# A change to a kernel

A Trainium2 kernel in raw Bass. Each change is traced through the code before it is run; then its result is given, and at the end why.

## The inputs

From the reference program:

~~~python
D_MODEL = 1024
BATCH = 1
SEQ = 2048
DEPTH = 1
CHUNK = 64
N_MEM = 256
HEAD_DIM = 64
N_Q_HEADS = 8
N_KV_HEADS = 2
Q_PER_KV = N_Q_HEADS // N_KV_HEADS
WINDOW = 128
WINDOW_CHUNKS = WINDOW // CHUNK
ATTN_WIDTH = N_Q_HEADS * HEAD_DIM
KV_WIDTH = N_KV_HEADS * HEAD_DIM
POOL_WINDOWS = (2, 4, 8, 16)
POOL_GROUPS = len(POOL_WINDOWS)
POOL_WIDTH = D_MODEL // 2
POOL_GROUP_DIM = POOL_WIDTH // POOL_GROUPS
N_X_HEADS = 4
X_HEAD_DIM = D_MODEL // 8
X_WIDTH = N_X_HEADS * X_HEAD_DIM
N_BRANCHES = 3
IN_WIDTH = ATTN_WIDTH + 2 * KV_WIDTH + POOL_WIDTH + X_WIDTH
D_FF = 4 * D_MODEL
EPS = 1e-6
NEG_INF = -1e30
kernel_name = "gated_hybrid_window_pool_memory_block"
_drawn_inputs = setup_inputs
def setup_inputs(seed: int = 0) -> dict:
    key = jax.random.key(seed)
    ks = jax.random.split(key, 20)
    f32 = jnp.float32
    def nrm(k, shape, fan_in):
        return jax.random.normal(k, shape, f32) * (fan_in ** -0.5)
    def gain(k, shape):
        return 1.0 + 0.02 * jax.random.normal(k, shape, f32)
    return {
        "x": jax.random.normal(ks[0], (BATCH, SEQ, D_MODEL), f32),
        "mem": jax.random.normal(ks[1], (BATCH, N_MEM, D_MODEL), f32),
        "norm_mix_g": gain(ks[2], (DEPTH, D_MODEL)),
        "norm_mem_g": gain(ks[3], (DEPTH, D_MODEL)),
        "w_in": nrm(ks[4], (DEPTH, D_MODEL, IN_WIDTH), D_MODEL),
        "attn_sinks": 0.5 * jax.random.normal(ks[5], (DEPTH, N_Q_HEADS), f32),
        "w_pool": nrm(ks[6], (DEPTH, POOL_GROUPS, POOL_GROUP_DIM, POOL_GROUP_DIM), POOL_GROUP_DIM),
        "pool_scale": gain(ks[7], (DEPTH, POOL_WIDTH)),
        "w_mem_kv": nrm(ks[8], (DEPTH, D_MODEL, 2 * X_WIDTH), D_MODEL),
        "w_branch_attn": nrm(ks[9], (DEPTH, ATTN_WIDTH, D_MODEL), ATTN_WIDTH),
        "w_branch_pool": nrm(ks[10], (DEPTH, POOL_WIDTH, D_MODEL), POOL_WIDTH),
        "w_branch_mem": nrm(ks[11], (DEPTH, X_WIDTH, D_MODEL), X_WIDTH),
        "w_gate": nrm(ks[12], (DEPTH, D_MODEL, N_BRANCHES * D_MODEL), D_MODEL),
        "b_gate": 0.02 * jax.random.normal(ks[13], (DEPTH, N_BRANCHES * D_MODEL), f32),
        "w_out": nrm(ks[14], (DEPTH, D_MODEL, D_MODEL), D_MODEL),
        "norm_mlp_g": gain(ks[15], (DEPTH, D_MODEL)),
        "w_up": nrm(ks[16], (DEPTH, D_MODEL, D_FF), D_MODEL),
        "w_down": nrm(ks[17], (DEPTH, D_FF, D_MODEL), D_FF),
        "norm_final_g": gain(ks[18], (D_MODEL,)),
    }
def setup_inputs(seed=0):
    import zlib
    import numpy as np
    out = dict(_drawn_inputs(seed))
    spreads = {}
    factors = {'norm_mix_g': 5.168,
     'norm_mem_g': 8.0,
     'attn_sinks': 8.0,
     'pool_scale': 17.467,
     'b_gate': 8.0,
     'norm_mlp_g': 14.234,
     'norm_final_g': 8.449}
    for name, (base, spread) in spreads.items():
        noise = np.random.default_rng([zlib.crc32(name.encode()), seed]).standard_normal(out[name].shape)
        drawn = base * np.exp(spread * noise) if base else spread * noise
        out[name] = __import__('jax').numpy.asarray(drawn.astype(out[name].dtype))
    for name, factor in factors.items():
        out[name] = (out[name] * factor).astype(out[name].dtype)
    return out
~~~

## The kernel

This version passes the check below. Parts that the changes do not touch are left out, as marked.

~~~python
import concourse.bass as bass
from concourse import mybir
from concourse.alu_op_type import AluOpType as ALU
F32 = mybir.dt.float32
F32R = mybir.dt.float32r
ACT = mybir.ActivationFunctionType
AX_X = mybir.AxisListType.X
P = 128
D = 1024
KT = D // P
SEQ = 2048
TB = 512
NBLK = SEQ // TB
# ... lines 14 to 21 left out
GROUPS = 4
POOL_WINDOWS = (2, 4, 8, 16)
PAD = 16
# ... lines 25 to 41 left out
MEM_AT = 13
# ... lines 43 to 117 left out
def orders():
    w, tiles = [], []
    for b in range(NBLK):
# ... lines 121 to 128 left out
    for j in range(4):
        w.append((2, NBLK - 1, j))
        tiles += [(2, NBLK - 1, j, z) for z in range(2)]
# ... lines 132 to 141 left out
def build(nc, a, out):
# ... lines 143 to 164 left out
    inv_cnt = sb("inv_cnt", [P, GROUPS, PAD])
# ... lines 166 to 199 left out
    PM_MIX, PM_MLP, PM_MEM, PM_BG, PM_PS = 0, 8, 16, 24, 48
# ... lines 201 to 207 left out
    pos = there("pos", [P, PAD], 178)
# ... lines 209 to 238 left out
    head = there("head", [P, GROUPS, PAD], 125)
# ... lines 240 to 244 left out
    u_pads = [there(f"u_pad{i}", [P, GROUPS, PAD + TB], kb) for i, kb in enumerate((188, 144))]
    win_sums = [there(f"win_sum{i}", [P, GROUPS, PAD + TB], kb) for i, kb in enumerate((196.25, 152.25))]
    win_tmps = [there(f"win_tmp{i}", [P, PAD + TB], kb) for i, kb in enumerate((125.5, 160.5))]
# ... lines 248 to 255 left out
    wp_hi = there("wp_hi", [P, GROUPS, P], 188, F32R)
    wp_lo = there("wp_lo", [P, GROUPS, P], 190, F32R)
    wp_st = there("wp_st", [P, GROUPS, P], 192)
# ... lines 259 to 291 left out
    u_ld = sem("u_ld")
# ... lines 293 to 328 left out
    win = sem("win")
    pooled = sem("pooled")
# ... lines 331 to 344 left out
    mrg_st = [[sem(f"mrg_st{b}{j}") for j in range(4)] for b in range(NBLK)]
# ... lines 346 to 517 left out
    with block:
        @block.sync
        def _(sp):
# ... lines 521 to 596 left out
            def load_pool_branch(u):
                if u >= 2:
                    sp.wait_ge(f_done, u - 1)
                sp.dma_start(b_st[u % 2][:], w_poolb[:, u % GROUPS, u // GROUPS * TB:(u // GROUPS + 1) * TB]).then_inc(b_ld[u % 2], 16)
            def store_fused(u):
                sp.wait_ge(f_rdy, u + 1)
                g, h = u % GROUPS, u // GROUPS
# ... lines 604 to 776 left out
            def load_u(b):
                lead = PAD if b else 0
                sp.dma_start(pooling(b)[0][:, :, PAD - lead:], proj_v[:, T_U:T_U + 4, b * TB - lead:(b + 1) * TB]).then_inc(u_ld, 16)
# ... lines 780 to 785 left out
                for part, tile in enumerate((w_hi[:, i % WS], w_lo[i % WS][:])):
                    sp.dma_start(tile.bitcast(F32).rearrange("p k n -> p (k n)"), parts_d[part, e[0], e[2]]).then_inc(w_ld[i % WS], 16)
            def load_gates(k):
                if k >= len(WEIGHTS):
                    return
                r, b, j = WEIGHTS[k]
                if k >= GS:
                    done = WEIGHTS[k - GS] + (1,)
                    if done[0] == 1:
                        sp.wait_ge(*taken(done))
                    else:
                        sp.wait_ge(sum_rdy, ADD_AT[done] + 1)
                else:
                    sp.wait_ge(prod, PROD * (IN_END - 1) + (5, 6, 6, PROD)[k])
                t = T_GATE + 8 * r + 2 * j
                sp.dma_start(temp[:, k % GS], proj_v[:, t:t + 2, columns(b)]).then_inc(g_ld[k % GS], 16)
            def mixer_fetch():
                sp.wait_ge(mk_done, VISITS)
                load_att(0)
            def memory_fetch():
                sp.wait_ge(s_lo_done, ALL_IN)
                sp.dma_start(q_mem[:], proj_v[:, T_QM:T_QM + 4, columns(0)]).then_inc(qm_ld, 16)
                sp.wait_ge(mk_kept, 16 * (VISITS // 2))
                sp.dma_start(mem_k[:], mk_d[:, 0:4, :]).then_inc(qm_ld, 16)
                for h in range(2):
                    sp.dma_start(mem_v[:, :, h * PC:(h + 1) * PC], mk_d[:, 4 + 2 * h:6 + 2 * h, :]).then_inc(qm_ld, 16)
            def mixers():
                load_gates(3)
                load_u(1)
                for i in range(3, len(WEIGHTS)):
                    e = WEIGHTS[i]
                    if e == (2, NBLK - 1, 3):
                        out_fetch()
                    load_weight(i)
                    if e in W_AT and W_AT[e] >= GS:
                        load_gates(W_AT[e])
                    if e == (0, 0, 0):
                        for s in range(4):
                            sp.wait_ge(up_st[s], 16 * IN_END)
                    if e[0] == 0 and e[2] == 3 and e[1] + 1 < NBLK:
                        sp.wait_ge(pv_done, 4 * (e[1] + 1))
                        load_att(e[1] + 1)
                    if e == (0, NBLK - 1, 3):
                        sp.wait_ge(pv_done, 4 * NBLK)
                        for j in (0, 2):
                            sp.wait_ge(mrg_st[2][j], 16)
                        load_piece(IN_END)
                        load_slot(OUT_JOB, 0)
                        load_slot(OUT_JOB, 1)
                    if e[0] == 1 and e[1] and e[2] == 0 and e[1] + 1 < NBLK:
                        sp.wait_ge(pooled, e[1] + 1)
                        load_u(e[1] + 1)
                    if e[0] == 1 and e[1] and e[2] == 1:
                        sp.wait_ge(ms_done, 4 * e[1])
                        sp.dma_start(q_mem[:], proj_v[:, T_QM:T_QM + 4, columns(e[1])]).then_inc(qm_ld, 16)
            def out_fetch():
                sp.wait_ge(mv_done, 4 * NBLK)
                load_piece(IN_END + 1)
                load_slot(OUT_JOB, 2)
            def out_rest():
                for j in range(4):
                    sp.wait_ge(mrg_st[2][j], 16)
                load_slot(OUT_JOB, 3)
                load_slot(OUT_JOB, 4)
                for s in (5, 6):
                    sp.wait_ge(r_lo_done, PROD * OUT_JOB + s - 4)
                    load_slot(OUT_JOB, s)
                sp.wait_ge(r_lo_done, PROD * OUT_JOB + 5)
                load_rows(IN_END)
                sp.wait_ge(s_lo_done, PROD * IN_END + 6)
                load_rows(IN_END + 1)
            def head_piece():
                for n in range(2):
                    load_piece(n)
                sp.wait_ge(s_lo_done, PROD)
                load_piece(2)
                store_tile(0, 1, C11, 0, 0)
                store_tile(0, 2, C21, 1, 0)
                sp.wait_ge(tq_rdy, 4)
                load_rows(1)
                store_tile(0, 3, C12, 0, 1)
                store_tile(0, 0, C22, 1, 1)
            head_piece()
            jobs(1, IN_END)
            mixers()
            out_rest()
            jobs(IN_END, NQT)
            for k, i in enumerate((1, 0)):
                sp.wait_ge(fin_rdy, N_DOWN + 2 * k)
                sp.dma_start(out_v[N_DOWN - 1][:, i], g_out[:, i]).then_inc(row_st[row_slot(NQT - 1)], 16)
            for s in range(2):
                sp.wait_ge(row_st[s], 16 * (row_stores(NQT, s) + (1 if s == row_slot(NQT - 1) else 0)))
        @block.scalar
        def _(act):
            def op(*args, **kw):
                return nc.scalar.activation(*args, **kw)
            def row_sums(p):
                for t in (2 * p, 2 * p + 1):
                    act.wait_ge(x_ld[t], 16)
                    if t:
                        act.wait_ge(sums, t)
# ... lines 887 to 938 left out
            def take_p1(n):
                act.wait_ge(prod, PROD * n + A11 + 1)
                if n == IN_END:
                    act.wait_ge(mrg_st[NBLK - 1][0], 16)
# ... lines 943 to 1004 left out
            def pool_rows_high():
                act.wait_ge(misc_done, 2)
                for g in range(GROUPS):
# ... lines 1008 to 1047 left out
            def jobs(lo, hi):
                for n in range(lo, hi):
# ... lines 1050 to 1071 left out
                    if more:
                        s_split(n + 1, 0)
                    if first and n != OUT_END:
                        r_split(j, 5)
                        r_split(j, 6)
                    if last and early(j + 1) > 1:
                        r_split(j + 1, 1)
                    if more:
                        s_split(n + 1, 1)
                    if last and early(j + 1) > 2:
                        r_split(j + 1, 2)
                    if n != OUT_END:
                        norm_tiles(n - 1)
                    if more:
                        s_split(n + 1, 2)
                    if last and early(j + 1) == 1:
                        r_split(j + 1, 1)
                    if last and early(j + 1) > 3:
                        r_split(j + 1, 3)
                    if 0 <= n - MEM_VISIT < VISITS // 2:
                        visit_high(2 * (n - MEM_VISIT) + 1)
                    if n == IN_END - 1:
                        act.wait_ge(prod, PROD * n + 3)
                        pool_parts(0)
                    finish(n, C22, 1)
                    if n == OUT_END:
                        row_squares(n - 1)
                    if more:
                        s_split(n + 1, 3)
                    finish(n, C11, 2)
                    if more:
                        s_split(n + 1, 4)
                    if last and early(j + 1) == 1:
                        r_split(j + 1, 2)
                    finish(n, C21, 3)
                    if n == OUT_END:
                        norm_tiles(n - 1)
                    if n == FUSE_AT - 1:
                        pool_rows_high()
                    if 0 <= n - FUSE_AT < FUSED:
                        pool_branch_high(n - FUSE_AT)
                    if 1 <= n - FUSE_AT <= FUSED:
                        take_fused(n - FUSE_AT - 1)
                    if 0 <= n - SPLIT_AT < PARTS:
                        branch_high(n - SPLIT_AT)
                    if n == MEM_SPLIT:
                        memory_high()
# ... lines 1119 to 1129 stand in the diff
                act.wait_ge(nb_rdy, k + 1)
                for h in range(NQ):
                    op(scores[:, h, :], scores[:, h, :], ACT.Exp, scale=ATT_SCALE, bias=nb_[:, h:h + 1],
                       accum_out=den_[:, h:h + 1])
                op(es[:], sn[:], ACT.Exp).then_inc(ex_done, 1)
            def take_probs(k):
                for f in range(2):
                    act.wait_ge(tr_done, 2 * k + f + 1)
                    last = op(pt[:, f * HALF:(f + 1) * HALF, :].rearrange("p h n -> p (h n)"), ps[:, ATT + 2 + f, :], ACT.Copy)
                last.then_inc(pt_rdy, 1)
            def y0_high(k):
                act.wait_ge(pv_done, k + 1)
                op(y0_tile(y0_hi, k % 4), by_chunk(ps[:, ATT + 3, :]), ACT.Copy, scale=0.5).then_inc(y0_hi_done, 1)
            def y2_high(k):
                act.wait_ge(mv_done, k + 1)
                j = k % 4
                op(y2_hi[:, j, :], ps[:, ATT + 2, :], ACT.Copy, scale=0.5).then_inc(y2_hi_done, 1)
            def mem_values_high():
                act.wait_ge(qm_ld, 64)
                for s in range(4):
                    act.wait_ge(up_st[s], 16 * IN_END)
                for t in range(MT):
                    last = op(mem_v_hi[t][:], mem_v[:, t, :], ACT.Copy)
                last.then_inc(mvh_rdy, 1)
            def mem_exps(k):
                act.wait_ge(mnb_rdy, k + 1)
                for t in range(TT):
                    last = op(m_scores[:, t, :], ps[:, ATT + t // 2, (t % 2) * NMEM:(t % 2 + 1) * NMEM],
                              ACT.Exp, scale=MEM_SCALE, bias=nb[:, t:t + 1], accum_out=den[:, t:t + 1])
                last.then_inc(mex_done, 1)
            def mem_step(b, j):
                k = 4 * b + j
                if k:
# ... lines 1163 to 1168 stand in the diff
            def mixers():
                for b in range(NBLK):
                    for z in range(2):
                        e = ("v", b, z)
                        act.wait_ge(tile_done, TILE[e] + 1)
                        op(v_tm[:, 4 * z:4 * z + 4, :].rearrange("p t n -> p (t n)"), ring(e), ACT.Copy).then_inc(bank_of(e), 1)
                    if b:
                        y2_high(4 * b - 1)
                    k = TT * b
                    att_exps(k)
                    if b == 0:
                        take_probs(0)
                        att_exps(1)
                        y0_high(0)
                        att_exps(2)
                        take_probs(1)
                        y0_high(1)
                        att_exps(3)
                        take_probs(2)
                        y0_high(2)
                        mem_exps(0)
                        take_probs(3)
                        y0_high(3)
                        mem_values_high()
                    for i in range(TT if b else 0):
                        take_probs(k + i)
                        if i + 1 < TT:
                            att_exps(k + i + 1)
                        y0_high(k + i)
# ... lines 1198 to 1204 stand in the diff
                for p in range(3):
                    row_sums(p)
                top_high(0)
                row_sums(3)
                top_high(1)
                head_s_split((0, 0))
                head_s_split((0, 1))
                top_high(2)
                top_high(3)
                act.wait_ge(par_rdy, 1)
                low_quarters(2)
                low_quarters(3)
                head_s_split((1, 0))
                head_s_split((1, 1))
                for s in (4, 6, 2, 1):
                    r_split(0, s)
                s_split(1, 0)
                r_split(0, 3)
                head_evict(C11)
                head_evict(C21)
                head_evict(C12)
                s_split(1, 1)
                s_split(1, 2)
                head_evict(C22)
                op(flag[:, 2:3], m_half[:, 2:3], ACT.Copy).then_inc(ev_act, 1)
                op(flag[:, 4:5], m_half[:, 2:3], ACT.Copy).then_inc(c11_rdy, 1)
                for i in range(3, 6):
                    s_split(1, i)
                r_split(0, 5)
            head_piece()
            jobs(1, IN_END)
            mixers()
            first_parts(OUT_JOB)
            jobs(IN_END, NQT)
            last_squares()
        @block.vector
        def _(dve):
            v = nc.vector
            steps = [0]
            def chained(ins):
                ins.then_inc(d, 1)
                steps[0] += 1
                dve.wait_ge(d, steps[0])
            dve.wait_ge(setup, 2)
            chained(v.tensor_scalar(dist[CHUNK:P, :], dist[CHUNK:P, :], -float(CHUNK), None, ALU.add))
            for g, w in enumerate(POOL_WINDOWS):
                last = v.tensor_scalar(inv_cnt[:, g, :], pos[:], float(w), None, ALU.min)
            chained(last)
            v.reciprocal(inv_cnt[:], inv_cnt[:])
            chained(v.scalar_tensor_tensor(out=bias[:, 0, :], in0=dist[:], scalar=-1.0, in1=dist[:], op0=ALU.mult, op1=ALU.max))
            chained(v.tensor_copy(dist[:], bias[:, 0, :]))
            for c in range(4):
                for r in range(2):
                    rows_ = slice(r * CHUNK, (r + 1) * CHUNK)
                    last = v.tensor_scalar(bias[rows_, c, :], dist[rows_, :], -SLOPES[2 * c + r] / ATT_SCALE, None, ALU.mult)
# ... lines 1260 to 1262 left out
            v.tensor_scalar(half_bg[:], par[:, PM_BG:PM_BG + 24], 0.5, None, ALU.mult)
            v.tensor_scalar(par[:, 0:24], par[:, 0:24], float(D) ** 0.5, None, ALU.mult)
            last = v.tensor_scalar(par[:, PM_PS:PM_PS + 4], par[:, PM_PS:PM_PS + 4], 0.5, None, ALU.mult)
            chained(last)
            v.tensor_copy(flag[:, 0:1], m_half[:, 0:1]).then_inc(par_rdy, 1)
            def gain(g0, h):
                return par[:, g0 + 4 * h:g0 + 4 * h + 4].rearrange("p (k o) -> p k o", o=1).broadcast_to([P, 4, P])
# ... lines 1270 to 1276 left out
            chained(v.tensor_scalar(sink8[:], sink[:], 1.0 / ATT_SCALE, None, ALU.mult))
            def take_quarter(p, h, i):
                dve.wait_ge(xtr_done, turned(p, h, i))
                v.tensor_tensor(x_quarter(h, i)[:, :, p * P:(p + 1) * P],
                                ps[:, turned_bank(p, h, i), :].rearrange("p (k n) -> p k n", n=P),
                                gain(PM_MIX, h), ALU.mult).then_inc(q_rdy, 1)
# ... lines 1283 to 1286 left out
            def top_low(p, i):
# ... lines 1288 to 1290 left out
                v.tensor_tensor(lo_[:, :, c], x_quarter(0, i)[:, :, c], hi_[:, :, c].bitcast(F32), ALU.subtract)\
                    .then_inc(top_lo, 1)
            def head_s_low(q):
                half, m = q
                dve.wait_ge(s_hi_done, HEAD_S[q])
                v.tensor_tensor(s_lo[:, HEAD_RING[q]], quarter(0, half, m), s_hi[:, HEAD_RING[q]].bitcast(F32), ALU.subtract)\
                    .then_inc(s_lo_done, 1 if q == (1, 1) else 2)
            def slot_sum(s):
                if s == 2:
                    dve.wait_ge(*taken_out(3, 0, 1))
                    ins = v.tensor_tensor(res_raw[:, 2], b12_raw[:], b11_raw[:], ALU.subtract)
                elif s == 1:
# ... lines 1303 to 1305 left out
                    ins = v.tensor_tensor(t1_raw[:], res_raw[:, 5], res_raw[:, 2], ALU.subtract)
                elif s == 3:
                    dve.wait_ge(top_lo, 8)
                    ins = v.tensor_tensor(b12_raw[:], res_raw[:, 5], b12_raw[:], ALU.subtract)
                else:
                    dve.wait_ge(tq_rdy, 3)
                    dve.wait_ge(r_lo_done, HEAD_AT[6])
                    ins = v.tensor_tensor(res_raw[:, 5], b21_raw[:], t1_raw[:], ALU.subtract)
                ins.then_inc(tq_rdy, 1)
            def head_low(s):
# ... lines 1316 to 1320 left out
                v.tensor_tensor(res_lo[:, s], r_src(0, s), res_hi[:, s].bitcast(F32), ALU.subtract)\
                    .then_inc(r_lo_done, 2 if s == 5 else 1)
            def s_low(n, i):
                dve.wait_ge(s_hi_done, PROD * n + i + 1)
                slot = ring_slot(n, i)
                v.tensor_tensor(s_lo[:, slot], s_src(n, i), s_hi[:, slot].bitcast(F32), ALU.subtract).then_inc(s_lo_done, 1)
            def r_low(j, s):
                dve.wait_ge(r_hi_done, PROD * j + s + 1)
                if j == OUT_JOB and s >= 4:
                    dve.wait_ge(sum_rdy, ADD_AT[2, NBLK - 1, (0, 2, 3)[s - 4], 1] + 1)
                v.tensor_tensor(res_lo[:, s], r_src(j, s), res_hi[:, s].bitcast(F32), ALU.subtract).then_inc(r_lo_done, 1)
            def r_low_part(j, half):
                k = slice(2 * half, 2 * half + 2)
                if half == 0:
                    dve.wait_ge(r_hi_done, PROD * (j + 1))
                    if j == OUT_JOB:
                        dve.wait_ge(sum_rdy, ADD_AT[2, NBLK - 1, 3, 1] + 1)
                v.tensor_tensor(res_lo[:, 6, k, :], r_src(j, 6)[:, k, :], res_hi[:, 6, k, :].bitcast(F32), ALU.subtract)\
                    .then_inc(r_half if half == 0 else r_lo_done, 1)
            def s_sums(n, which):
# ... lines 1341 to 1348 left out
                elif which == S3:
                    ins = v.tensor_tensor(a21, a11, a21, ALU.subtract)
                elif which == S2:
                    dve.wait_ge(*sums_of(n, 1))
                    dve.wait_ge(s_lo_done, PROD * n)
                    ins = v.tensor_tensor(s2, s1, a11, ALU.subtract)
                else:
                    dve.wait_ge(s_lo_done, PROD * n + S2 + 1)
                    ins = v.tensor_tensor(s2, a12, s2, ALU.subtract)
# ... lines 1358 to 1363 left out
            def take_u2(n):
                dve.wait_ge(prod, PROD * n + S2 + 1)
                dve.wait_ge(ev_act, n + 1)
                if n == IN_END:
                    dve.wait_ge(mrg_st[NBLK - 1][1], 16)
# ... lines 1369 to 1403 left out
            def final_tiles(n):
                dve.wait_ge(rs_pow, normed(n) + 1)
                for i in range(2):
                    t = rows_of(n)[:, i, :]
                    last = v.scalar_tensor_tensor(out=t, in0=t, scalar=rrs[:, i:i + 1], in1=g_fin[:],
                                                  op0=ALU.mult, op1=ALU.mult)
                last.then_inc(fin_rdy, 1)
            def last_rows():
# ... lines 1412 to 1415 left out
                def with_g(i, h):
                    v.tensor_tensor(g_out[:, i, h * TB:(h + 1) * TB], row_part(i, h), g_fin[:, h * TB:(h + 1) * TB], ALU.mult)\
# ... lines 1418 to 1430 left out
                dve.wait_ge(row_add, done + 3)
                with_g(1, 0)
                variance(1, 3)
                dve.wait_ge(prod, PROD * n + S4 + 1)
                v.tensor_tensor(row_part(0, 1), row_part(0, 1), acc(n, S4), ALU.add).then_inc(row_add, 1)
                dve.wait_ge(row_add, done + 4)
                with_g(0, 1)
                variance(0, 4)
                dve.wait_ge(with_gain, 4)
                dve.wait_ge(rs_pow, k + 2)
                v.tensor_scalar(g_out[:, 0, TB:D], g_out[:, 0, TB:D], rrs[:, 0:1], None, ALU.mult).then_inc(fin_rdy, 1)
            def take_ht(n, r):
                if not hosts(n):
                    return
                k = across(n)
                dve.wait_ge(xt_rdy, 2 * k + r + 1)
                if n == IN_END and r == 0:
                    for m in (2, 3):
                        dve.wait_ge(mrg_st[NBLK - 1][m], 16)
                if k:
                    dve.wait_ge(ht_st[r], 16 * k)
                if summed(n):
                    dve.wait_ge(hs_done, 4 * summed(n))
                    if r:
                        dve.wait_ge(hs_st, 64 * summed(n))
                g0 = PM_MLP if out_job(n) else PM_MEM if n == MEM_AT else PM_MIX
                for h in range(2):
                    last = v.tensor_tensor(ht[:, r, 4 * h:4 * h + 4, :],
                                           ps[:, 6 + h, :].rearrange("p (k n) -> p k n", n=P), gain(g0, h), ALU.mult)
                last.then_inc(ht_done, 1)
            def pool_rows_low():
                dve.wait_ge(wp_hi_done, GROUPS)
                for g in range(GROUPS):
                    last = v.scalar_tensor_tensor(out=wp_lo[:, g, :], in0=ps[:, 6, g * P:(g + 1) * P],
                                                  scalar=par[:, PM_PS + g:PM_PS + g + 1], in1=wp_hi[:, g, :].bitcast(F32),
                                                  op0=ALU.mult, op1=ALU.subtract)
                last.then_inc(wp_rdy, 1)
            def fused_low(u):
                dve.wait_ge(f_hi_done, u + 1)
                v.tensor_tensor(f_lo[:], ps[:, 6 + u % 2, :], f_hi[:].bitcast(F32), ALU.subtract).then_inc(f_rdy, 1)
            def branch_low(i):
                dve.wait_ge(part_hi_done, i + 1)
                v.tensor_tensor(br_lo[:], br_st[:], br_hi[:].bitcast(F32), ALU.subtract).then_inc(part_lo_done, 1)
            def pool_branch_low(u):
                dve.wait_ge(b_hi_done, u + 1)
                v.tensor_tensor(b_lo[u % 2][:], b_st[u % 2][:], b_hi[u % 2][:].bitcast(F32), ALU.subtract).then_inc(b_lo_done, 1)
            def pool_mean_of(b, g0, g1):
# ... lines 1478 to 1487 stand in the diff
                if b == 0:
                    chained(v.tensor_tensor(head[:], win_sum[:, :, PAD:2 * PAD], inv_cnt[:], ALU.mult))
                for g, w in enumerate(POOL_WINDOWS):
                    last = v.scalar_tensor_tensor(out=win_sum[:, g, PAD:], in0=win_sum[:, g, PAD:], scalar=1.0 / w,
                                                  in1=u_pad[:, g, PAD:], op0=ALU.mult, op1=ALU.subtract)
# ... lines 1493 to 1499 stand in the diff
            def visit_low(u):
                dve.wait_ge(part_hi_done, PARTS + u + 1)
                v.tensor_tensor(mk_lo[u % 2][:], mk_st[u % 2][:], mk_hi[u % 2][:].bitcast(F32), ALU.subtract).then_inc(part_lo_done, 1)
            def jobs(lo, hi):
                for n in range(lo, hi):
                    j, first, last, more = job_of(n), starts(n), turns(n), n + 1 < hi
                    if first and early(j) < 4 and n != OUT_END:
                        r_low(j, 3)
                    if first and (j == OUT_JOB or n > lo and early(j) == 4):
                        r_low(j, 4)
                    if 0 <= n - MEM_VISIT < VISITS // 2:
                        visit_low(2 * (n - MEM_VISIT))
                    if n == OUT_END:
                        take_u2(n)
                    s_low(n, 6)
                    if more:
                        s_sums(n + 1, S2)
                    if n == OUT_END + 2:
                        take_ht(n - 3, 1)
                    elif n not in (OUT_END, OUT_END + 1):
                        take_ht(n - 2, 1)
                    if first and not (j == OUT_JOB or n == OUT_END or n > lo and early(j) == 4):
                        r_low(j, 4)
                    if n != OUT_END:
                        take_u2(n)
                    if last:
                        r_low(j + 1, 0)
                    if n == LAST_DOWN + 1:
                        dve.wait_ge(late_ld, 48)
                        chained(v.tensor_scalar(g_fin[:], g_fin[:], float(D) ** 0.5, None, ALU.mult))
                    if first and n != OUT_END:
                        r_low(j, 5)
                        r_low_part(j, 0)
                    if more and not first:
                        s_low(n + 1, 0)
                    if has_norm(n - 1) and n != OUT_END:
                        row_var(n - 1)
                    if last and early(j + 1) > 1:
                        r_low(j + 1, 1)
                    if is_final(n - 1):
                        final_tiles(n - 1)
                    if last and early(j + 1) > 2:
                        r_low(j + 1, 2)
                    if n == IN_END - 1:
                        pool_low(0)
                        v.tensor_copy(bias0[:, :, CHUNK:], bias[:, :, CHUNK:])
                        chained(v.memset(bias0[:, :, 0:CHUNK], -FAR))
# ... lines 1547 to 1610 left out
            def att_max(k):
# ... lines 1612 to 1619 left out
                    chained(with_bias(bias, 0, 2))
                else:
                    with_bias(bias0, 0, 1)
                    chained(with_bias(bias, 1, 1))
                chained(v.tensor_reduce(mx[:], scores[:], AX_X, ALU.max))
                chained(v.tensor_tensor(mx2[:], mx[:], sink8[:], ALU.max))
                chained(v.tensor_scalar(nb_[:], mx2[:], -ATT_SCALE, None, ALU.mult))
                v.tensor_tensor(sn[:], sink[:], nb_[:], ALU.add).then_inc(nb_rdy, 1)
            def att_scale(k):
                scores, es, den_ = scores_of[k % 2], ess[k % 2], dens[k % 2]
                dve.wait_ge(ex_done, k + 1)
                chained(v.tensor_tensor(den2[:], den_[:], es[:], ALU.add))
                chained(v.reciprocal(rd[:], den2[:]))
                v.tensor_tensor(scores[:], scores[:], per_row(rd, NQ, WIN_KEYS), ALU.mult).then_inc(p_rdy, 1)
            def y0_low(b, i):
                dve.wait_ge(y0_hi_done, 4 * b + i + 1)
                for c in range(2):
                    cs = slice(i * P + c * CHUNK, i * P + (c + 1) * CHUNK)
                    last = v.scalar_tensor_tensor(
                        out=y0_lo[:, :, cs], in0=by_chunk(ps[:, ATT + 3, :])[:, c], scalar=0.5,
                        in1=y0_hi[:, :, cs].bitcast(F32), op0=ALU.mult, op1=ALU.subtract)
                last.then_inc(y0_done, 1)
            def y2_low(k):
                j = k % 4
                dve.wait_ge(y2_hi_done, k + 1)
                v.scalar_tensor_tensor(out=y2_lo[:, j, :], in0=ps[:, ATT + 2, :], scalar=0.5,
                                       in1=y2_hi[:, j, :].bitcast(F32),
                                       op0=ALU.mult, op1=ALU.subtract).then_inc(y2_done, 1)
            def mem_values_low():
                dve.wait_ge(mvh_rdy, 1)
                for t in range(MT):
                    last = v.tensor_tensor(mem_v_lo[:, t, :], mem_v[:, t, :], mem_v_hi[t][:].bitcast(F32), ALU.subtract)
                last.then_inc(mvl_rdy, 1)
            def mpt_low(k):
                for t in (1, 0):
                    dve.wait_ge(mpt_rdy, MT * k + 2 - t)
                    last = v.tensor_tensor(m_pt_lo[:, t, :], ps[:, ATT + 2 + t, :], m_pt_hi[:, t, :].bitcast(F32), ALU.subtract)
                last.then_inc(mpl_rdy, 1)
            def mem_max(b, j):
                dve.wait_ge(ms_done, 4 * b + j + 1)
                chained(v.tensor_reduce(mx[:, 0:NXH], ps[:, ATT:ATT + 2, :].rearrange("p a (h n) -> p (a h) n", h=2),
                                        AX_X, ALU.max))
                v.tensor_scalar(nb[:, 0:NXH], mx[:, 0:NXH], -MEM_SCALE, None, ALU.mult).then_inc(mnb_rdy, 1)
            def mem_scale(b, j):
                dve.wait_ge(mex_done, 4 * b + j + 1)
                chained(v.reciprocal(rd[:, 0:TT], den[:, 0:TT]))
                for f in range(2):
# ... lines 1667 to 1674 stand in the diff
            def gated(e, z):
                r, b, j = e
                t, k = e + (z,), W_AT[e]
                dve.wait_ge(tile_done, TILE[t] + 1)
                dve.wait_ge(g_ld[k % GS], 16 * (k // GS + 1))
                if r == 1 and z == 0:
                    if b == 0 and j == 1:
                        for s in range(4):
                            dve.wait_ge(up_st[s], 16 * IN_END)
                    if b >= 2:
                        dve.wait_ge(mrg_st[b - 2][j], 16)
                to = resid[b % 2][j][:, z, :] if r == 1 else temp[:, k % GS, z, :]
                v.scalar_tensor_tensor(out=to, in0=temp[:, k % GS, z, :], scalar=1.0, in1=ring(t),
                                       op0=ALU.add, op1=ALU.mult).then_inc(bank_of(t), 1)
            def first_local():
                att_max(0)
                gated((1, 0, 0), 0)
                gated((1, 0, 0), 1)
                att_scale(0)
                att_max(1)
                gated((1, 0, 1), 0)
                att_max(2)
                att_scale(1)
                y0_low(0, 0)
                gated((1, 0, 1), 1)
                gated((1, 0, 2), 0)
                att_scale(2)
                att_max(3)
                gated((1, 0, 2), 1)
                y0_low(0, 1)
                gated((1, 0, 3), 0)
                att_scale(3)
                mem_max(0, 0)
                y0_low(0, 2)
                gated((1, 0, 3), 1)
                mem_scale(0, 0)
                y0_low(0, 3)
                mem_values_low()
            def local(b):
                k = TT * b
                att_max(k)
                y2_low(k - 1)
                for i in range(TT):
                    p, q = step_pieces(b, i)
                    if i:
                        y0_low(b, i - 1)
                        att_scale(k + i)
                    gated(p, 0)
                    gated(p, 1)
                    if i == 0:
                        att_scale(k)
                    if i + 1 < TT:
                        att_max(k + i + 1)
                    else:
                        mem_max(b, 0)
                    gated(q, 0)
                    if i == TT - 1:
                        y0_low(b, i)
                    gated(q, 1)
            def mem_step(b, j):
                e, ahead = (0, b, j), b + 1 < NBLK
                if j:
                    mpt_low(4 * b + j - 1)
                    mem_max(b, j)
                elif b:
# ... lines 1740 to 1751 stand in the diff
                        pool_mean_of(b + 1, 3, 4)
                    mpt_low(4 * b + 3)
            def mixers():
                for b in range(NBLK):
                    if b:
                        local(b)
                    else:
                        first_local()
# ... lines 1760 to 1766 stand in the diff
                s_sums(IN_END, S3)
                s_sums(IN_END, S2)
                last = [(j, z) for j in range(4) for z in range(2)]
                for j, z in last:
                    gated((2, NBLK - 1, j), z)
                    if (j, z) == (0, 0):
                        s_low(IN_END, 0)
                        s_low(IN_END, 1)
                    elif (j, z) == (0, 1):
                        s_low(IN_END, 2)
                        s_sums(IN_END, S4)
                        s_low(IN_END, 3)
                    elif (j, z) == (1, 0):
                        r_low(OUT_JOB, 0)
                    elif (j, z) == (1, 1):
                        s_low(IN_END, 4)
                        s_low(IN_END, 5)
                    elif (j, z) == (2, 0):
                        r_low(OUT_JOB, 1)
                    elif (j, z) == (2, 1):
                        r_low(OUT_JOB, 2)
            def head_piece():
                take_quarters(0)
                take_quarters(1)
                top_low(0, 0)
                take_quarters(2)
                top_low(1, 0)
                head_s_low((0, 0))
                top_low(2, 0)
                take_quarter(3, 0, 0)
                top_low(0, 1)
                top_low(3, 0)
                take_quarter(3, 0, 1)
                head_s_low((0, 1))
                for p in range(1, 4):
                    top_low(p, 1)
                slot_sum(2)
                head_s_low((1, 0))
                head_s_low((1, 1))
                slot_sum(1)
                head_low(4)
                slot_sum(3)
                head_low(6)
                head_low(2)
                head_low(1)
                s_sums(1, S1)
# ... lines 1813 to 1833 left out
        def _(pool):
# ... lines 1835 to 1839 left out
            g_.iota(pos[:], [[1, PAD]], base=1, channel_multiplier=0, allow_small_or_imprecise_dtypes=True)
# ... lines 1841 to 1844 left out
            def row_scales(p):
# ... lines 1846 to 1851 left out
                for t in (2 * p, 2 * p + 1):
                    g_.tensor_scalar(diag[:, t, :], ident[:], srs[:, t:t + 1], None, ALU.mult).then_inc(diag_rdy, 1)
            for p in range(4):
                row_scales(p)
            def s_sums(n, which):
# ... lines 1857 to 1867 left out
                elif which == S3:
                    ins = g_.tensor_tensor(a21, a11, a21, ALU.subtract)
                elif which == S2:
# ... lines 1871 to 1873 left out
                    ins = g_.tensor_tensor(s2, s1, a11, ALU.subtract)
                else:
                    pool.wait_ge(s_lo_done, PROD * n + S2 + 1)
                    ins = g_.tensor_tensor(s2, a12, s2, ALU.subtract)
# ... lines 1878 to 1883 left out
            def h_sums(n, which):
# ... lines 1885 to 1888 left out
                if which == 1:
# ... lines 1890 to 1894 left out
                    ins = g_.tensor_tensor(h_sum[1], b12, b11, ALU.subtract)
                elif which == 3:
                    ins = g_.tensor_tensor(h_sum[3], b22, b12, ALU.subtract)
                elif which == 2:
                    pool.wait_ge(hs_done, k + 1)
                    ins = g_.tensor_tensor(h_sum[2], b22, h_sum[1], ALU.subtract)
                else:
                    pool.wait_ge(hs_done, k + 3)
                    ins = g_.tensor_tensor(h_sum[4], b21, h_sum[2], ALU.subtract)
# ... lines 1904 to 1917 left out
            def weight_rows(u):
                i, b = u // NBLK, u % NBLK
# ... lines 1920 to 1929 left out
            def weight_sums(u):
                i, b = u // NBLK, u % NBLK
                b11, b12, b21, b22 = tin[:, 0, 0:TB], tin[:, 0, TB:D], tin[:, 1, 0:TB], tin[:, 1, TB:D]
                pool.wait_ge(t_ld, 32 * u + 32)
                g_.tensor_tensor(b11, b12, b11, ALU.subtract).then_inc(t_sum, 1)
                g_.tensor_tensor(b12, b22, b12, ALU.subtract).then_inc(t_sum, 1)
                pool.wait_ge(t_sum, 4 * u + 1)
                g_.tensor_tensor(b22, b22, b11, ALU.subtract).then_inc(t_sum, 1)
                pool.wait_ge(t_sum, 4 * u + 3)
                g_.tensor_tensor(b21, b21, b22, ALU.subtract).then_inc(t_sum, 1)
# ... lines 1940 to 1942 left out
            def windows(b):
                u_pad, win_sum, win_tmp = pooling(b)
# ... lines 1945 to 1948 left out
                for g in range(GROUPS):
                    cur = u_pad[:, g, :]
                    for s in range(g + 1):
                        dst = win_sum[:, g, :] if (g - s) % 2 == 0 else win_tmp[:]
# ... lines 1953 to 1955 left out
                        g_.tensor_tensor(dst[:, first:], cur[:, first:], cur[:, first - sh:PAD + TB - sh], ALU.add)\
# ... lines 1957 to 1959 left out
            def jobs(lo, hi):
                for n in range(lo, hi):
# ... lines 1962 to 1982 left out
                    if n == POOL_AHEAD:
                        pool.wait_ge(mk_done, VISITS)
                        pool.wait_ge(mk_kept, 16 * (VISITS // 2))
                        g_.memset(u_pads[0][:, :, 0:PAD], 0.0).then_inc(pad_rdy, 1)
# ... lines 1987 to 2001 left out
            def mixers():
                for b in range(NBLK):
# ... lines 2004 to 2006 left out
                    if b + 1 < NBLK:
# ... lines 2008 to 2010 left out
                for j in range(4):
                    add_gated(2, NBLK - 1, j)
# ... lines 2013 to 2019 left out
        def _(pe):
# ... lines 2021 to 2141 left out
            def pool_rows_across():
                pe.wait_ge(late_ld, 16)
                pe.wait_ge(ht_done, 2 * across(IN_END))
                for g in range(GROUPS):
                    last = transpose(ps[:, 6, g * P:(g + 1) * P], wp_st[:, g, :])
                last.then_inc(misc_done, 1)
            def fuse_pool(u):
# ... lines 2149 to 2153 left out
                g = u % GROUPS
# ... lines 2155 to 2319 left out
            def mixers():
                pe.wait_ge(pad_rdy, 2)
                pe.wait_ge(ev_dve, POSTS * (IN_END - 1) + U3)
                for b in range(NBLK):
# ... lines 2324 to 2343 left out
                branch_part((2, NBLK - 1, 0), 0, (0, 3))
                mem_values(NBLK - 1, 3)
                branch_part((2, NBLK - 1, 0), 1, (0, 3))
                for z in range(2):
                    branch_part((2, NBLK - 1, 0), z, (3, 4))
                for j in range(1, 4):
                    for z in range(2):
                        branch((2, NBLK - 1, j), z)
# ... lines 2352 to 2371 left out
~~~

## The check

Each version is built for the chip and then run in the instruction-level simulator with its race detector on. The run must end, and the outputs must be finite and agree with the reference within bounds. A version can fail by a data race, a semaphore race, a deadlock, NaN or inf, wrong values, a read of memory that it has not written, or a refusal by the build. The simulator fills memory that was never written with NaN and refuses most reads of bytes that still belong to an earlier tile.

## Change 1, to the kernel above

~~~diff
--- before.py
+++ after.py
@@ -1119,11 +1119,11 @@
                     if more:
                         s_split(n + 1, 5)
                 finish(hi - 1, C12, 4)
-            def pool_parts(b):
-                act.wait_ge(pooled, b + 1)
+            def pool_parts(b, g0=0, g1=GROUPS):
                 if b:
                     act.wait_ge(tile_done, TILE[1, b - 1, 3, 1] + 1)
-                for g in range(GROUPS):
+                for g in range(g0, g1):
+                    act.wait_ge(pooled, GROUPS * b + g + 1)
                     op(y1_hi[:, g, :], pooling(b)[1][:, g, PAD:], ACT.Copy).then_inc(pooled_hi, 1)
             def att_exps(k):
                 scores, nb_, sn, es, den_ = (t[k % 2] for t in (scores_of, nbs, sns, ess, dens))
@@ -1163,6 +1163,8 @@
                     mem_exps(k)
                 if j:
                     y2_high(k - 1)
+                if j == 3 and b + 1 < NBLK:
+                    pool_parts(b + 1, 0, 3)
                 for t in (1, 0):
                     act.wait_ge(mt_done, 2 * k + 2 - t)
                     op(m_pt_hi[:, t, :], ps[:, ATT + 2 + t, :], ACT.Copy).then_inc(mpt_rdy, 1)
@@ -1198,7 +1200,7 @@
                     for j in range(4):
                         mem_step(b, j)
                     if b + 1 < NBLK:
-                        pool_parts(b + 1)
+                        pool_parts(b + 1, 3, 4)
                 s_split(IN_END, 0)
                 y2_high(4 * NBLK - 1)
             def head_piece():
@@ -1478,10 +1480,8 @@
                 u_pad, win_sum, _ = pooling(b)
                 dve.wait_ge(win, 10 * (b + 1))
                 for g in range(g0, g1):
-                    last = v.scalar_tensor_tensor(out=win_sum[:, g, PAD:], in0=win_sum[:, g, PAD:], scalar=1.0 / POOL_WINDOWS[g],
-                                                  in1=u_pad[:, g, PAD:], op0=ALU.mult, op1=ALU.subtract)
-                if g1 == GROUPS:
-                    last.then_inc(pooled, 1)
+                    v.scalar_tensor_tensor(out=win_sum[:, g, PAD:], in0=win_sum[:, g, PAD:], scalar=1.0 / POOL_WINDOWS[g],
+                                           in1=u_pad[:, g, PAD:], op0=ALU.mult, op1=ALU.subtract).then_inc(pooled, 1)
             def pool_mean(b):
                 u_pad, win_sum, _ = pooling(b)
                 dve.wait_ge(win, 10 * (b + 1))
@@ -1493,7 +1493,7 @@
                 if b == 0:
                     chained(last)
                     last = v.tensor_tensor(win_sum[:, :, PAD:2 * PAD], head[:], u_pad[:, :, PAD:2 * PAD], ALU.subtract)
-                last.then_inc(pooled, 1)
+                last.then_inc(pooled, GROUPS)
             def memory_low():
                 dve.wait_ge(m_hi_done, 1)
                 v.tensor_tensor(m_lo[:], m_raw[:], m_hi[:].bitcast(F32), ALU.subtract).then_inc(m_lo_done, 1)
@@ -1667,8 +1667,8 @@
                     half = m_scores[:, 2 * f:2 * f + 2, :]
                     v.tensor_tensor(half, half, rd[:, 2 * f:2 * f + 2].rearrange("p (h o) -> p h o", o=1)
                                     .broadcast_to([P, 2, NMEM]), ALU.mult).then_inc(mp_rdy, 1)
-            def pool_low(b):
-                for g in range(GROUPS):
+            def pool_low(b, g0=0, g1=GROUPS):
+                for g in range(g0, g1):
                     dve.wait_ge(pooled_hi, 4 * b + g + 1)
                     v.tensor_tensor(y1_lo[:, g, :], pooling(b)[1][:, g, PAD:], y1_hi[:, g, :].bitcast(F32),
                                     ALU.subtract).then_inc(pooled_lo, 1)
@@ -1740,12 +1740,14 @@
                     mem_scale(b, j)
                 if j == 2 and ahead:
                     pool_mean_of(b + 1, 0, 1)
-                gated(e, 0)
                 if j == 3 and ahead:
                     pool_mean_of(b + 1, 1, 3)
+                gated(e, 0)
                 if j:
                     mem_scale(b, j)
                     y2_low(4 * b + j - 1)
+                if j == 3 and ahead:
+                    pool_low(b + 1, 0, 3)
                 gated(e, 1)
                 if j == 3:
                     if ahead:
@@ -1760,7 +1762,7 @@
                     for j in range(4):
                         mem_step(b, j)
                     if b + 1 < NBLK:
-                        pool_low(b + 1)
+                        pool_low(b + 1, 3, 4)
                 y2_low(4 * NBLK - 1)
                 dve.wait_ge(mrg_st[2][3], 16)
                 s_sums(IN_END, S1)
~~~

### Trace

1. The diff, hunk by hunk.
   - ACT `pool_parts(b, g0, g1)`: one wait `pooled >= GROUPS*b+g+1` per group. It touches `pooled`, `y1_hi[:, g]`, `win_sum`, `pooled_hi`.
   - ACT `mem_step`: at `j == 3`, `pool_parts(b + 1, 0, 3)` stands before the `m_pt_hi` copies.
   - ACT `mixers`: only group 3 remains after the steps.
   - DVE `pool_mean_of`: every group increments `pooled` by 1, where one increment per block stood before.
   - DVE `pool_mean`: the last op increments `pooled` by `GROUPS`.
   - DVE `pool_low`: range `g0..g1`; `y1_lo`, `pooled_lo`.
   - DVE `mem_step`: means of groups 1 and 2 move ahead of `gated(e, 0)`; `pool_low(b + 1, 0, 3)` stands before `gated(e, 1)`.
   - DVE `mixers`: `pool_low(b + 1, 3, 4)`.

2. Counts of `pooled`. Block 0: `last.then_inc(pooled, GROUPS)` gives 4. Block 1: group 0 at `mem_step(0, 2)` gives 5, groups 1 and 2 at `mem_step(0, 3)` give 6 and 7, group 3 gives 8. Block 3 ends at 16. ACT waits for 1..4 in block 0, 5..8 in block 1 and 13..16 in block 3. Each wait names the increment of its own group, and all increments come from the DVE. The ACT side agrees.

3. Does the new ACT wait close a cycle with the DVE? For b=0, j=3, k=3, ACT runs `mem_exps(3)`, `y2_high(2)`, then waits for `pooled` 5, 6, 7. DVE runs `mpt_low(2)`, `mem_max(0,3)`, the means of groups 1 and 2, `gated(e, 0)`, `mem_scale`, `y2_low(2)`, then `pool_low(1, 0, 3)`. `mem_exps(3)` needs `mnb_rdy` 4 from `mem_max`, which stands ahead. `mem_scale` needs `mex_done` 4, which ACT issues before `pool_parts`. `y2_low(2)` needs `y2_hi_done` 3, also ahead. `pool_low` needs `pooled_hi` 5..7, from copies needing only `pooled` 5..7 and `tile_done`. The ACT wait on `mt_done` comes after and is fed through `mem_scale`. No cycle on the printed lines.

4. Does the moved mean wait for something later? Its wait is `dve.wait_ge(win, 10 * (b + 1))`, so `win >= 20` for block 1. The same count is already required by `pool_mean_of(1, 0, 1)` at j=2. The move adds no dependency.

5. Are `y1_hi` and `y1_lo` overwritten too early? `pool_parts(1)` first waits `tile_done >= TILE[1, 0, 3, 1] + 1`, the last tile of branch 1 of block 0, which reads them. PE matmuls finish in program order, and that tile precedes the mem steps whose `gated((0, 0, j))` consume later tiles. The DVE write of `y1_lo` follows `pooled_hi`, which ACT raises after that wait. The second call `pool_parts(1, 3, 4)` repeats the wait. Closed. The `pooled_hi` order is groups 0, 1, 2, 3, counts 5..8, as `pool_low` expects with `4 * b + g + 1`.

6. Operands. `win_sum[:, g, PAD:]` is 512 fp32 in SBUF, read by ACT and DVE, outputs unchanged. No shape changed and no new buffer exists. The removed `if g1 == GROUPS` leaves the increment on each instruction itself, so ACT sees completion of that group.

7. Who else waits on `pooled`? SP does, in `mixers`, and the diff has no hunk there:
   `if e[0] == 1 and e[1] and e[2] == 0 and e[1] + 1 < NBLK: sp.wait_ge(pooled, e[1] + 1); load_u(e[1] + 1)`.
   Before, at e=(1,1,0), the wait for 2 meant that blocks 0 and 1 had both been averaged. Now 4 is present after block 0, during `jobs`, so the wait for 2 holds at once. At e=(1,2,0) the wait for 3 also holds from block 0, where it formerly meant block 2. Both guards have lost their meaning.

8. What do they guard? `load_u(2)` writes `pooling(2)[0]`, all four groups, 528 columns. The body of `pooling` is left out. Two pads exist, `u_pads` at 188 and 144. `load_u(1)` is issued at the head of SP `mixers` with no wait on `pooled`, which suggests, but does not show, that block 1 uses another pad than block 0. The old guard on `load_u(2)` demanded block 1's means, and that on `load_u(3)` block 2's: the discipline of one pad reused by blocks 1, 2 and 3, with the 188 pad for block 0 alone. With strict alternation the guard would have been one block stricter than required. The printed waits favour the shared pad but do not prove it.

9. Does another wait order `load_u(2)` after block 1's readers under the shared pad? The readers are Pool `windows(1)`, reading `cur = u_pad[:, g, :]`, and DVE `pool_mean_of(1, ...)` at `mem_step(0, 2)` and `mem_step(0, 3)`, reading `in1=u_pad[:, g, PAD:]`; group 3's mean comes near the end of `mem_step(0, 3)`. SP before e=(1,1,0) waits for `up_st`, for `pv_done >= 4` at (0,0,3), for a freed weight slot and for a gate slot. `pv_done` 4 comes from attention of block 0, before the mem steps. `load_weight` and `load_gates` run ahead of use by a ring depth (`WS`, `GS`), so they vouch only for pieces several entries earlier, not for the end of `mem_step(0, 3)`. `ms_done >= 4` stands at (1,1,1), after this load. Nothing printed orders the DMA write after the DVE read of group 3. The DMA runs on its own queues, and the Trainium skill gives only semaphores as ordering.

10. Under alternation instead, is `load_u(3)` safe? It would write block 1's pad. At (0,1,3) SP waits `pv_done >= 8`, which follows `att_scale(7)`, itself behind block 1's means on the DVE and behind its `chained` waits. That case would be mostly ordered, so the verdict leans on step 8. A side question is `u_ld`: `load_u(1)` and `load_u(2)` may now both be in flight while Pool waits for block 1's count. The Trainium skill warns that two DMAs sharing a semaphore can fill each other's count. Whether Pool has passed its wait by then lies in omitted lines.

11. Weighing. Ranks: first, `load_u(2)` overwriting the pad that block 1's means still read, since the SP thresholds stayed at one count per block while `pooled` now counts four; second, the possible mixing of `u_ld` counts; deadlock and operand faults close in steps 3 to 6. The forecast is a data race on the pad between the SP DMA and the block 1 readers, with a pass possible only if `pooling` alternates and the rest of the order holds.

Verdict before the run: it fails with a data race (chance of passing: 10 in 100).

### Result

The version failed with a data race.

~~~text
RaceCondition: Single-core race (core 0)
READ(u_pad1_142) without proper synchronization with prior op WRITE(u_pad1_142) that updates u_ld to 48, but this READ only waited on u_ld >= 32. The prior op is SDMA packets on HWDGE queue of SP (qSPDynamicHW) engines 0,1,2,3,4,5,6,7,8,9,10,11,12,13,14,15 (#373 on engine 0).
Prior Instruction I-894 :  SP DMACopy wait:S[pooled]>=2 out=[dt.float32@u_pad1_142_set:[[2112, 128], [528, 4], [1, 528]]] in=[dt.float32@proj_d_set+1573872:[[2048, 128], [262144, 4], [1, 528]]] queue=qSPDynamicHW mode=Copy oob_is_err=True cce_op=AluOpType.bypass single_packet=False ant_dge_precooked=True  update:S[u_ld]+=16
Current Instruction I-8412 : DVE TensorScalarPtr wait:S[win]>=20 out=[dt.float32@win_sum1_144_set+16:[[2112, 128], [1, 512]]] in=[dt.float32@win_sum1_144_set+16:[[2112, 128], [1, 512]], 0.5, dt.float32@u_pad1_142_set+16:[[2112, 128], [1, 512]]] op0=AluOpType.mult reverse0=False op1=AluOpType.subtract reverse1=False apply_transpose=False is_tensor_scalar_addr=False is_scalar_tensor_tensor=True is_tensor_tensor_scan=False negate_second_output=False  update:S[pooled]++1
~~~

## Trying a fix

Steps 7 to 9 found it: I-894 is `load_u(2)` (source column 1008 = 2·512−16) behind `pooled>=2`. I-8412, scalar 0.5, is block 1's group 0 mean on the same `u_pad1_142`, settling step 8's doubt. SP's threshold needs the factor `GROUPS`; ACT's waits already have it.

~~~diff
--- before.py
+++ after.py
@@ -834,5 +834,5 @@
                         load_slot(OUT_JOB, 1)
                     if e[0] == 1 and e[1] and e[2] == 0 and e[1] + 1 < NBLK:
-                        sp.wait_ge(pooled, e[1] + 1)
+                        sp.wait_ge(pooled, GROUPS * (e[1] + 1))
                         load_u(e[1] + 1)
                     if e[0] == 1 and e[1] and e[2] == 1:
~~~

SP now waits for 8 before `load_u(2)` and 12 before `load_u(3)`: the group 3 means of blocks 1 and 2, as before the change. Only one of these loads is then outstanding against the pad, so `u_ld` counts stay apart. A cycle through `pool_low(b + 1, 0, 3)`, now ahead of that mean, looks excluded by step 3. The left-out waits in `windows`, likely on `pooled_lo` or `pooled`, are the remaining risk. Chance of passing: 87 in 100.

The patched version passed the check.

The run bears out the new thresholds 8 and 12; the patched version was not run on a chip. The patch cures the fault: it restores the order before the change and gives up none of the per-group handoff to ACT. The forecast leans on step 3 against a cycle, but that step covers ACT and DVE, not SP's longer wait; the run shows that this wait ends. What it says of `windows` is a guess at left-out lines.

## Why change 1 failed

The rule that decides the case is that a write that reuses a buffer from another engine or queue must be ordered after every read of the old contents, here by semaphores, directly or through other waits. It comes from the message and the code. Before the change, SP's unscaled count stood for whole averaged blocks, and that protected the same line. The Trainium skill's DMA page gives the issuing sequencer's semaphore wait as what holds a DMA back, so a chip could read block 2's data in block 1's means (not run).

The trace in hindsight. The trace's forecast was right, and by the real cause. Step 7 decided it, and step 9 found no other order before the DVE reads; both hold.

Step 8 rested on left-out lines, since the body of `pooling` is not printed. It inferred from the old guard that blocks 1 and 2 share a pad, and the message settles this for those two blocks. Step 10's alternation case falls away with it. Step 2 says that each ACT wait names the increment of its own group; that is true of blocks 1 to 3, but in block 0 one increment of 4 meets all four waits.

The `u_ld` doubt of step 10 is not settled for the failing version. In the patched version `load_u(2)` comes after block 1's means, hence after `win` 20, which likely follows Pool's wait on block 1's load.

To carry over. When a change alters how many counts of a semaphore stand for one piece of work, as here from one per block to one per group, recompute every wait on it on every engine, including a DMA queue's guard on reusing a buffer that the diff does not touch.
